# A change to a kernel

A Trainium2 kernel in raw Bass. Each change is traced through the code before it is run; then its result is given, and at the end why.

## The inputs

From the reference program:

~~~python
D_MODEL = 1024
BATCH = 1
SEQ = 512
DEPTH = 2
HEAD_DIM = 64
RET_HEADS = 8
DIL_HEADS = 8
SB_HEADS = D_MODEL // HEAD_DIM
RET_WIDTH = RET_HEADS * HEAD_DIM
DIL_WIDTH = DIL_HEADS * HEAD_DIM
SB_WIDTH = SB_HEADS * HEAD_DIM
HYB_IN = 4 * RET_WIDTH + 3 * DIL_WIDTH
D_FF = 2816
BLOCK = 128
RET_CHUNK = 128
RET_ROPE_THETA = 10000.0
ROPE_THETA = 500000.0
ROPE_DIM = HEAD_DIM // 4
DILATED_PATTERNS = ((128, 1), (512, 4), (2048, 16))
NORM_EPS = 1e-6
GN_EPS = 1e-5
N_EVEN = (DEPTH + 1) // 2
N_ODD = DEPTH // 2
MIX_WIDTH = D_MODEL
POOL_WIDTH = D_MODEL // 2
POOL_WINDOWS = (2, 4, 8, 16)
POOL_GROUPS = len(POOL_WINDOWS)
POOL_GC = POOL_WIDTH // POOL_GROUPS
NSA_HEADS = (MIX_WIDTH - POOL_WIDTH) // HEAD_DIM
KV_GROUPS = 2
HEADS_PER_GROUP = NSA_HEADS // KV_GROUPS
N_BRANCH = 3
CMP_LEN = 32
CMP_STRIDE = 16
SEL_LEN = 64
SEL_TOPN = 16
WINDOW = 512
Q_BLOCK = 128
D_FF_2 = 4 * D_MODEL
ROPE_THETA_2 = 10000.0
EPS = 1e-6
NEG = -1e30
FORCED_SCORE = 1e4
def setup_inputs(seed=0):
    out = dict(first_inputs(seed))
    for name, value in second_inputs(seed + 1).items():
        if name != "x":
            out[name + "_2"] = value
    return out
def setup_inputs(seed=0):
    import zlib
    import numpy as np
    out = dict(_drawn_inputs(seed))
    spreads = {}
    factors = {'ffn1_norm': 3.903,
     'ffn2_norm': 5.185,
     'ret_gn': 6.666,
     'final_norm': 2.67,
     'b_mod_2': 2.736,
     'norm1_2': 6.794,
     'q_norm_2': 8.0,
     'k_norm_2': 8.0}
    for name, (base, spread) in spreads.items():
        noise = np.random.default_rng([zlib.crc32(name.encode()), seed]).standard_normal(out[name].shape)
        drawn = base * np.exp(spread * noise) if base else spread * noise
        out[name] = __import__('jax').numpy.asarray(drawn.astype(out[name].dtype))
    for name, factor in factors.items():
        out[name] = (out[name] * factor).astype(out[name].dtype)
    return out
~~~

## The kernel

This version passes the check below. Parts that the changes do not touch are left out, as marked.

~~~python
from contextlib import ExitStack
import numpy as np
import concourse.bass as bass
from concourse import mybir
P = 128
SEQ = 512
D = 1024
KC = D // P
TB = SEQ // P
HD = 64
DEPTH = 2
D_FF = 2816
D_FF_2 = 4096
RET_W = 512
SLAB = 2048
FF_CHUNKS = D_FF // P
FF2_HALF = D_FF_2 // P // 2
N_CMP, CMP_LEN, CMP_STRIDE = 31, 32, 16
# ... lines 19 to 26 left out
RADD = bass.bass_isa.ReduceOp.add
CONST_COLS = {}
PARAM_COLS = {}
def layout(table, items):
    at = 0
    for name, width in items:
# ... lines 33 to 47 left out
class Cursor:
    def __init__(self):
        self.slab = 0
        self.proj = 0
        self.outp = 0
        self.outs = 0
        self.norm = 0
# ... lines 55 to 57 left out
        self.bcasts = 0
        self.hnorms = 0
        self.order = range(KC)
        self.fresh = False
        self.pending_split = None
        self.late_split = None
        self.pending = None
        self.swiglus = 0
        self.deferred = False
# ... lines 67 to 75 left out
        self.sb = 0
# ... lines 77 to 82 left out
        self.begun = 0
# ... lines 84 to 89 stand in the diff
    pairs = (hi - lo) // 2
# ... lines 91 to 99 left out
def hybrid_stack_kernel(nc, A, out, stop=None):
# ... lines 101 to 174 left out
    with ExitStack() as ctx:
        place = [16512]
        def sb(name, shape, dt=F32, at=None):
            words = int(np.prod(shape[1:]))
            offset = place[0] if at is None else at
            t = nc.alloc_sbuf_tensor_at(name, shape, dt, offset=offset)
            if at is None:
                place[0] += (words * 4 + 31) // 32 * 32
            return t
        def sem(name):
            return ctx.enter_context(nc.semaphore(name))
        xT = sb("xT", [P, KC, SEQ])
        raw = sb("raw", [P, 2, SLAB])
        w_hi = sb("w_hi", [P, 2, SLAB], F32R)
        w_lo = sb("w_lo", [P, 2, SLAB], F32R)
        h_at = place[0]
        h_hi = sb("h_hi", [P, KC, SEQ], F32R)
        h_lo_at = place[0]
        h_lo = sb("h_lo", [P, KC, SEQ], F32R)
# ... lines 194 to 199 left out
        nbuf = sb("nbuf", [P, 2, SEQ])
        rstd = sb("rstd", [P, SEQ])
        m_in = sb("m_in", [P, 2, D])
        m_acc = sb("m_acc", [P, D])
        consts = sb("consts", [P, N_CONST])
        params = sb("params", [P, N_PARAM])
        mods = sb("mods", [P, DEPTH * 48])
        gmod = sb("gmod", [P, DEPTH, 2, KC])
        c_act = sb("c_act", [P, KC])
        gates = sb("gates", [P, TB, 24])
        small = sb("small", [P, 64])
        rcol = sb("rcol", [P, TB])
        r_both = small[:, 32:32 + TB]
# ... lines 213 to 220 left out
        cm_s = sb("cm_s", [P, 2, 32])
        pool_w = rstd[:, :].rearrange("p (g d) -> p g d", g=4)
        w2 = sb("w2", [P, 2, HD])
        hid = sb("hid", [P, 2, 32])
# ... lines 225 to 234 stand in the diff
        def PR(name, i, n=1):
            at, _ = PARAM_COLS[name]
            return params[:, at + i:at + i + n]
        s = {}
# ... lines 239 to 245 stand in the diff
            "att_y", "sb_z", "sb_abs", "sb_e", "sb_ln", "sb_sp", "sb_msk", "sb_sum",
            "sb_cut", "sb_a", "sb_exp", "sb_o", "sb_y", "pl_sum", "pl_tail", "pl_x", "pl_mm", "gate_t",
            "gate_sig", "cm_w", "cm_kp", "cm_h", "cm_act", "cm_o", "cm_k", "kd_copy", "cb_s", "cb_sm",
            "cb_sub", "cb_exp", "cb_t", "cb_pt", "cb_mix", "cb_o", "cb_w", "cb_y", "nh_mm", "nh_t", "nh_v", "oq_hi", "oq_lo", "oq_mm", "oq_x", "mod_silu", "mod_mul", "mod_add", "mod_red",
# ... lines 250 to 255 left out
        X_PARTS = (0, 2, 5, KC)
# ... lines 257 to 272 left out
        def part_hi(eng, i, part, parts):
            if part == 0:
                eng.wait_ge(w_loaded[i % 2], i * 16 + (32 - 16 * (i % 2)))
                eng.wait_ge(s["slab_used"], i - 1)
            cols = slice(part * SLAB // parts, (part + 1) * SLAB // parts)
            ins = eng.copy(w_hi[:, i % 2, cols], raw[:, i % 2, cols])
            if part == parts - 1:
                ins.then_inc(s["w_hi_done"], 1)
        def part_lo(eng, i, part, parts):
            if part == 0:
                eng.wait_ge(s["w_hi_done"], i + 1)
            cols = slice(part * SLAB // parts, (part + 1) * SLAB // parts)
            ins = eng.tensor_tensor(w_lo[:, i % 2, cols], raw[:, i % 2, cols], w_hi[:, i % 2, cols].bitcast(F32), ALU.subtract)
            if part == parts - 1:
                ins.then_inc(s["w_lo_done"], 1)
# ... lines 288 to 298 left out
        def proj_piece_T(pe, e, bank, piece, inc, soon=None):
# ... lines 300 to 307 left out
            if inc:
                mm.then_inc(s["slab_used"], 1)
# ... lines 310 to 319 stand in the diff
                mm = pe.matmul(ps[qk_rows(o), 1], PR("ones", 0, HD), act[:, 2 * j + o], start=(j == 0), stop=(j == 3),
                               skip_group_check=True)
            if j == 3:
                mm.then_inc(s["sums_done"], 1)
                c.sq += KC
        def pe_two_sums(pe, c, i):
            pe.wait_ge(s["sq_done"], c.sq + 2 * max(i, 3) + 2)
            for o in range(2):
                mm = pe.matmul(ps[qk_rows(o), 1], PR("ones", 0, HD), act[:, 8 * o + i], start=(i == 0), stop=(i == KC - 1),
                               skip_group_check=True)
            if i == KC - 1:
                mm.then_inc(s["sums_done"], 1)
                c.sq += 2 * KC
        def pe_fold(pe, c, col, n):
            pe.wait_ge(s["sums_copied"], c.norm)
            for b in range(TB):
                mm = pe.matmul(ps[:, 0, n * b:n * b + n], rstd[:, b * P:(b + 1) * P], PR("col_d", col, n),
                               start=(b == 0), stop=(b == TB - 1), skip_group_check=True)
            mm.then_inc(s["ssq_done"], 1)
        def pe_bcast(pe, c, of=rcol, bank=1, chain=6):
            c.chain += chain
            if c.norm == 1:
                pe.wait_ge(s["consts_loaded"], 16)
            pe.wait_ge(s["norm_chain"], c.chain)
            for b in range(TB):
                mm = pe.transpose(ps[:, bank, b * P:(b + 1) * P], of[:, b:b + 1].to_broadcast([P, P]), C("ident"))
            mm.then_inc(s["bcast_done"], 1)
        def pe_first_proj(pe, c):
            first = c.norm == 1
            if first:
# ... lines 350 to 360 stand in the diff
                    for n, (a, b) in enumerate(THREE):
                        mm = pe.matmul(ps[:, bank + piece], wbuf[a][:, c.slab % 2, at:at + P], hbuf[b][:, k],
# ... lines 363 to 368 stand in the diff
                elif c.deferred and i == (7 if first else 4):
                    pe_sums(pe, c, 3)
                elif c.deferred and i == 6 and not first:
                    pe_fold(pe, c, 0, 1)
            if first:
                c.soon = lambda: pe_fold(pe, c, 0, 1)
                c.mid = lambda: pe_bcast(pe, c)
            elif c.deferred:
                c.soon = lambda: pe_bcast(pe, c)
# ... lines 378 to 389 stand in the diff
            def step(j, e):
                pe.wait_ge(s["w_lo_done"], j + (s0 + 1))
                if not isinstance(j, int) or q0 + j >= 2:
                    pe.wait_ge(s["evac_act"], j + (q0 - 1))
                    pe.wait_ge(s["evac_dve"], j + (q0 - 1))
                bank = 4 + 2 * ((q0 + e) % 2)
                if kind == "G":
                    wbuf, hbuf = (w_hi, w_lo), (h_hi, h_lo)
# ... lines 398 to 534 left out
        def pe_outp(pe, c, n, after="act"):
# ... lines 536 to 595 left out
        def beside_proj(eng, c, n, last, step_work, split, a_split=None):
# ... lines 597 to 617 left out
        def a_split_hi(eng, c, j, e, ahead=0):
# ... lines 619 to 624 left out
        def a_split_lo(eng, c, j, e, ahead=0):
# ... lines 626 to 670 left out
                eng.tensor_tensor(xc, x, C(cos, 0, width), ALU.mult).then_inc(s["rope_cos"], 1)
# ... lines 672 to 691 left out
        def dve_hn_factor(eng, c, m, w, col, upto=None, eps=EPS):
# ... lines 693 to 890 left out
        def link(eng, ins, also=None):
            name = "dve_chain" if eng is nc.vector or "Vector" in type(eng).__name__ else "act_chain"
            if also is not None:
                name = also
            links[name] = links.get(name, 0) + 1
            ins.then_inc(s[name], 1)
            eng.wait_ge(s[name], links[name])
        @block.sync
        def _(sp):
# ... lines 900 to 926 left out
            for pi, ph in enumerate(phases):
# ... lines 928 to 973 left out
                elif ph[0] == "rope" and not decays_asked:
                    decays_asked = True
                    sp.wait_ge(s["x_ready"], KC * sum(q[0] == "outp" for q in phases[:pi]))
                    sp.dma_start(scr[:, 0:8], A["decays"].rearrange("h p t -> p h t")).then_inc(s["dec_loaded"], 16)
                elif ph[0] == "nsa_pre" and ph[2] == 0:
                    l = ph[1]
                    before = phases[:pi]
                    sp.wait_ge(s["x_ready"], KC * sum(q[0] == "outp" for q in before))
                    for g in range(2):
                        rows_g = slice(g * HD, g * HD + HD)
# ... lines 984 to 991 stand in the diff
# ... lines 992 to 1015 left out
        def norm_gain(ph, k):
            if ph[2] is None:
                return PR("norms", ph[1] * KC + k)
            return gmod[:, ph[2][0], ph[2][1] // 3, k:k + 1]
# ... lines 1020 to 1066 left out
        def evac_projection(ph, i, bank, mine):
            src = ps[:, bank + mine]
            if ph[0] == "retention":
                return act[:, 8 + i + 4 * mine], src
            if ph[0] == "projT":
                return act[:, ph[3] + 2 * i + mine], src
            src = src.rearrange("p (a n) -> p a n", a=2)
            two = slice(2 * mine, 2 * mine + 2)
            if ph[2][0] == 1536:
                return nsa_v[:, two], src
            v = ret_v if ph[2][0] in (1024, 3072, 3328) else head_v
            i += ph[3]
            return v[:, two, 256 * i:256 * i + 256], src
        STEPS = ("rope", "group_norm", "turn", "nsa_pre", "nsa")
        LATE = (("dilated",), STEPS + ("retention", "dilated"))
        def beside_projection(eng, c, ph, last, split, mine, name, next_ph=None, only=None):
            for i in range(len(ph[2])) if only is None else [only]:
                eng.wait_ge(s["slab_used"], c.slab + 1)
                bank = 4 + 2 * (c.proj % 2)
                then_split = False
# ... lines 1087 to 1093 stand in the diff
                    c.late_split = lambda n=c.slab: split(eng, n + 2, n)
                if ph[0] == "projG":
                    if mine == 0:
                        eng.copy(gates_T, ps[0:24, bank]).then_inc(s[name], 1)
# ... lines 1098 to 1103 stand in the diff
                elif ph[0] in ("projT", "retention") and mine == 1:
                    eng.wait_ge(s["rstd_done"], c.rstds)
                    for piece in range(2):
                        dst, src = evac_projection(ph, i, bank, piece)
                        scale = ph[4] if ph[0] == "projT" and ph[4] is not None and i < 2 else 1.0
                        ins = eng.scalar_tensor_tensor(dst, src, scale, rstd[:, :], ALU.mult, ALU.mult)
                    ins.then_inc(s[name], 1)
                elif ph[0] == "projV" and mine == 0:
                    eng.wait_ge(s["rstd_done"], c.rstds)
                    for b in range(TB):
                        dst, src = evac_projection(ph, i, bank, b // 2)
                        ins = eng.mul(dst[:, b % 2], src[:, b % 2], rcol[:, b:b + 1])
                    ins.then_inc(s[name], 1)
                else:
                    if c.proj:
                        eng.wait_ge(s[name], c.proj)
# ... lines 1120 to 1125 stand in the diff
            if c.late_split:
                c.late_split()
            c.late_split = None
        def wait_projections(eng, c):
            eng.wait_ge(s["evac_act"], c.proj)
            eng.wait_ge(s["evac_dve"], c.proj)
        @block.tensor
        def _(pe):
# ... lines 1134 to 1138 left out
            for ph in phases:
                if ph[0] == "norm":
                    c.norm += 1
# ... lines 1142 to 1164 stand in the diff
                    pe_proj(pe, c, len(ph[2]) - c.begun, "T")
# ... lines 1166 to 1172 left out
                elif ph[0] == "rope":
                    pe.wait_ge(s["evac_dve"], c.proj - 1)
# ... lines 1175 to 1334 left out
                elif ph[0] == "nsa":
# ... lines 1336 to 1362 left out
                    def pool(i):
                        if i not in POOL_UNITS:
# ... lines 1365 to 1370 stand in the diff
                                  ).then_inc(s["pl_mm"], 1)
                    pe_attention(pe, c, nsa_spec, pool)
                elif ph[0] == "nsa_pre":
# ... lines 1374 to 1383 left out
                        pe_hn_sum(pe, c, [k_cmp[:, 1, 0:N_CMP]], 16)
# ... lines 1385 to 1391 stand in the diff
                        c.begun = 1
# ... lines 1393 to 1440 left out
        def _(eng):
# ... lines 1442 to 1445 left out
            eng.copy(w_hi[:, 0, half], raw[:, 0, half]).then_inc(s["first_hi"], 1)
            eng.wait_ge(s["in_loaded"], 16)
            c.pending_split = lambda: split_hi(eng, 1, 1)
            for pi, ph in enumerate(phases):
                last = pi == last_slabs
                if ph[0] == "norm":
# ... lines 1452 to 1459 stand in the diff
                        elif i in X_PARTS:
                            if i == X_PARTS[1]:
# ... lines 1462 to 1500 stand in the diff
                elif ph[0] == "proj":
                    def work(j, e, bank, split):
                        q = c.proj + e
                        eng.wait_ge(s["slab_used"], j + (c.slab + 1))
# ... lines 1505 to 1507 left out
                        if ph[1] == "swiglu":
                            eng.wait_ge(s["gate_normed"], j + (c.proj - c.relus + 1))
                            eng.activation(stage[:, q % 2, 0:SEQ], stage[:, q % 2, 0:SEQ], ACT.Silu
                                           ).then_inc(s["evac_act"], 1)
                        else:
                            eng.wait_ge(s["ff_scaled"], j + (c.ffs + 1))
                            for piece in range(2):
                                half = stage[:, q % 2, piece * SEQ:(piece + 1) * SEQ]
                                at = bass.ds(j * 2 + (c0 + piece), 1)
                                ins = eng.activation(half, half, ACT.Relu, bias=f_bias[:, c.mod[0], at])
                            ins.then_inc(s["evac_act"], 1)
                        if split and begins:
                            split()
# ... lines 1521 to 1527 stand in the diff
                    beside_proj(eng, c, n, last, work, split_hi, a_split_hi)
# ... lines 1529 to 1587 left out
                elif ph[0] == "stick":
# ... lines 1589 to 1622 left out
                    for v in range(16):
# ... lines 1624 to 1626 left out
                        if half == 0:
# ... lines 1628 to 1634 stand in the diff
                                        eng.wait_ge(s["nh_mm"], p // 2 + 1)
                                    for b in range(2):
                                        t = 2 * (p % 2) + b
                                        ins = eng.mul(m_v[:, t, 256 * (p // 2 - 2):256 * (p // 2 - 1)],
                                                      ps[:, 6 + p % 2, b * 256:(b + 1) * 256], rcol[:, t:t + 1])
                                    ins.then_inc(s["nh_v"], 1)
                                if p % 2:
                                    split_hi(eng, s0 + p // 2 + 2, s0 + p // 2)
                        else:
                            if v == 1:
                                eng.wait_ge(s["slab_used"], s0)
# ... lines 1646 to 1727 left out
        def _(eng):
# ... lines 1729 to 1763 stand in the diff
                    eng.wait_ge(s["mod_col"], 16 * (g + 1))
                    of_l = slice(l * 48, l * 48 + 48)
                    eng.tensor_tensor(mods[:, of_l], mods[:, of_l], PR("b_mod", l * 48, 48), ALU.add
                                      ).then_inc(s["mod_bias"], 1)
                    eng.wait_ge(s["mod_bias"], l + 1)
                    for half in range(2):
                        scale = mods[:, l * 48 + (3 * half + 1) * KC:l * 48 + (3 * half + 2) * KC]
                        eng.tensor_scalar(gmod[:, l, half], scale, 1.0, None, ALU.add).then_inc(s["gmod_one"], 1)
                        eng.wait_ge(s["gmod_one"], 2 * l + half + 1)
# ... lines 1773 to 1788 stand in the diff
            ff_bias(1, 0)
            eng.wait_ge(s["consts_loaded"], 16)
            sums = [m_in[:, 0, 0:SEQ], m_in[:, 1, 0:SEQ]]
            n_sum = n_tail = 0
            for pi, ph in enumerate(phases):
# ... lines 1794 to 1797 left out
                for g, win in enumerate(POOL_WINDOWS):
# ... lines 1799 to 1816 left out
                    eng.wait_ge(s["pl_tail"], n_tail)
# ... lines 1818 to 1824 stand in the diff
        def _(eng):
            c = Cursor()
            eng.memset(nbuf[:, 0], 0.0).then_inc(s["zeroed"], 1)
# ... lines 1828 to 1835 left out
            def scale(g, bank):
                dve_hn_scale(eng, c, act[:, g], ps[:, bank], PR("ret_gn", g))
                eng.wait_ge(s["hn_done"], c.hn)
                eng.wait_ge(s["ret_gate"], 1)
                eng.tensor_tensor(act[:, g], act[:, g], act[:, 16 + g], ALU.mult).then_inc(s["ret_y"], 1)
            for pi, ph in enumerate(phases):
                last = pi == last_slabs
# ... lines 1843 to 1874 stand in the diff
                    def factor(mean, to):
                        link(eng, eng.tensor_scalar(ms, mean, EPS, None, ALU.add), "norm_chain")
                        c.roots += 1
                        eng.wait_ge(s["rms_done"], c.roots)
                        link(eng, eng.reciprocal(y, y), "norm_chain")
                        link(eng, eng.tensor_tensor(u, ms, y, ALU.mult), "norm_chain")
# ... lines 1881 to 1889 stand in the diff
                        if n == 0:
                            eng.wait_ge(s["consts_loaded"], 16)
                        c.bcasts += 1
                    else:
                        means = ps[:, 0, 0:2 * TB].rearrange("p (b a) -> p a b", a=2)
                        factor(means[:, 0], rcol[:, :])
                        link(eng, eng.tensor_tensor(ss, rcol[:, :], rcol[:, :], ALU.mult), "norm_chain")
                        link(eng, eng.tensor_tensor(ss, ss, means[:, 1], ALU.mult), "norm_chain")
                        factor(ss, r_both)
# ... lines 1899 to 1910 stand in the diff
                                eng.wait_ge(s["h_lo_done"], KC * m + i - 1)
                            eng.scalar_tensor_tensor(nbuf[:, i % 2], xT[:, k], gmod[:, l, part // 3, k:k + 1], ps[:, 1],
                                                     ALU.mult, ALU.mult).then_inc(s["h_full"], 1)
                        def low(i):
                            k = c.order[i]
                            at = l * 48 + part * KC + k
                            eng.wait_ge(s["h_hi_done"], KC * m + i + 1)
                            eng.scalar_tensor_tensor(h_lo[:, k], nbuf[:, i % 2], mods[:, at:at + 1],
                                                     h_hi[:, k].bitcast(F32), ALU.add, ALU.subtract
                                                     ).then_inc(s["h_lo_done"], 1)
                        full(0)
                        for i in range(KC):
# ... lines 1923 to 1936 stand in the diff
                    def work(j, e, bank, split):
# ... lines 1938 to 1940 left out
                        if ph[1] == "swiglu":
                            eng.wait_ge(s["slab_used"], j + (c.slab + 1))
                            eng.tensor_tensor(st[:, 0:SEQ], ps[:, bank], rstd[:, :], ALU.mult).then_inc(s["gate_normed"], 1)
                            eng.tensor_tensor(st[:, SEQ:], ps[:, bank + 1], rstd[:, :], ALU.mult).then_inc(s["up_normed"], 1)
# ... lines 1945 to 1949 left out
                            eng.tensor_tensor(dst, st[:, 0:SEQ], st[:, SEQ:], ALU.mult).then_inc(s["evac_dve"], 1)
# ... lines 1951 to 1959 left out
                            eng.tensor_tensor(dst, st, st, ALU.mult).then_inc(s["evac_dve"], 1)
# ... lines 1961 to 2052 left out
                elif ph[0] == "dilated":
# ... lines 2054 to 2057 left out
                    def hook(i):
# ... lines 2059 to 2062 left out
                        elif 5 <= i < 9:
# ... lines 2064 to 2067 left out
                            if i == 8:
                                eng.wait_ge(s["slab_used"], c.slab)
                                eng.wait_ge(s["evac_dve"], c.proj - 1)
                                eng.sem_inc(s["evac_dve"], 1)
# ... lines 2072 to 2077 left out
                elif ph[0] == "stick":
                    half = ph[1]
                    u0, s0 = 16 * half, c.slab
                    q_at, k_at, _, y_at = sb_homes(1)
# ... lines 2082 to 2088 stand in the diff
                        pair, J = sb_unit(u)
# ... lines 2090 to 2282 left out
        at, width = CONST_COLS[name]
# ... lines 2284 to 2339 left out
    cols = []
# ... lines 2341 to 2372 left out
    A = {n: nc.dram_tensor(f"in_{n}", a.shape, mybir.dt.from_np(a.dtype), kind="ExternalInput").ap()
         for n, a in arrays.items()}
# ... lines 2375 to 2378 left out
~~~

## The check

Each version is built for the chip and then run in the instruction-level simulator with its race detector on. The run must end, and the outputs must be finite and agree with the reference within bounds. A version can fail by a data race, a semaphore race, a deadlock, NaN or inf, wrong values, a read of memory that it has not written, or a refusal by the build. The simulator fills memory that was never written with NaN and refuses most reads of bytes that still belong to an earlier tile.

## Change 1, to the kernel above

~~~diff
--- before.py
+++ after.py
@@ -84,6 +84,12 @@
         self.gates = 0
         self.mod = None
         self.rstds = 0
+        self.kinds = 1
+        self.rewrite = False
+        self.first_scaled = False
+        self.scaled = 0
+        self.rewrites = 0
+        self.final = None
         self.mods = 0
         self.ffs = 0
 def first_then_pairs(eng, lo, hi, step):
@@ -225,10 +231,11 @@
         k_cmp = sb("k_cmp", [P, 2, 32])
         v_cmp = sb("v_cmp", [P, 2, 4 * HD])
         f_bias = sb("f_bias", [P, DEPTH, 2 * FF2_HALF])
+        n_bias = sb("n_bias", [P, DEPTH * 2])
         p_cmp = nbuf[:, :, :].rearrange("p a t -> p (a t)").rearrange("p (i h n) -> p i h n", i=TB, h=8)
         assert place[0] <= 229368, place[0]
         ps = ctx.enter_context(nc.psum_tensor("ps", [P, 8, SEQ], F32))
-        mod_rows = nc.dram_tensor("mod_rows", (DEPTH * 10, D), F32, kind="Internal").ap()
+        mod_rows = nc.dram_tensor("mod_rows", (DEPTH * 11, D), F32, kind="Internal").ap()
         def C(name, lo=0, n=None):
             at, width = CONST_COLS[name]
             return consts[:, at + lo:at + (width if n is None else lo + n)]
@@ -239,7 +246,7 @@
         for name in [
             "in_loaded", "first_loaded", "first_hi", "first_lo", "zeroed", "consts_loaded", "bank_done", "bcast_done", "gate_normed", "norm_chain", "x_final", "w_hi_done",
             "w_lo_done", "slab_used", "evac_act", "evac_dve", "a_hi_done", "a_lo_done", "up_normed", "x_ready",
-            "sq_done", "sums_done", "sums_copied", "ssq_done", "rms_done", "rstd_done", "h_full", "h_hi_done", "h_lo_done", "rope_cos",
+            "sq_done", "sums_done", "sums_copied", "ssq_done", "rms_done", "rstd_done", "h_full", "u_used", "gm_joined", "scaled", "pool_loaded", "h_hi_done", "h_lo_done", "rope_cos",
             "rope_rot", "rope_sin", "rope_done", "hn_sq", "hn_sum", "hn_ms", "hn_rms", "hn_chain", "hn_bcast",
             "hn_done", "dv_half", "ff_scaled", "bias_col", "bias_done", "dec_loaded", "ret_s", "ret_p", "ret_o", "ret_copy", "ret_mean", "ret_cen", "ret_gate",
             "ret_y", "att_s", "att_max", "att_exp", "att_t", "att_pt", "att_o", "att_rec", "att_r", "att_rc", "att_w",
@@ -310,10 +317,6 @@
         def keep_warm(pe, bank, n=1):
             for _ in range(n):
                 pe.matmul(ps[:, bank], h_hi[:, 7, 0:P], h_hi[:, 7], start=True, stop=True)
-        def keep_warm_by_weights(pe, c, n):
-            pe.wait_ge(s["w_lo_done"], c.slab + 1)
-            for _ in range(n):
-                pe.matmul(ps[:, 2], w_hi[:, c.slab % 2, 0:P], w_hi[:, c.slab % 2, 0:SEQ], start=True, stop=True)
         def pe_sums(pe, c, j):
             pe.wait_ge(s["sq_done"], c.sq + (4, 4, 6, 8)[j])
             for o in range(2):
@@ -350,11 +353,9 @@
                 pe.wait_ge(s["first_lo"], 1)
             else:
                 pe.wait_ge(s["w_lo_done"], c.slab + 1)
-            bank = 4 + 2 * (c.proj % 2)
-            wbuf, hbuf = (w_hi, w_lo), (h_hi, h_lo)
-            for i, k in enumerate(c.order):
-                if first and i == KC // 2:
-                    pe.wait_ge(s["w_lo_done"], 1)
+            def chunk(i, k):
+                bank = 4 + 2 * (c.proj % 2)
+                wbuf, hbuf = (w_hi, w_lo), (h_hi, h_lo)
                 pe.wait_ge(s["h_lo_done"], KC * (c.hnorms - 1) + max(i, 1) + 1)
                 for piece in range(2):
                     at = k * 256 + piece * P
@@ -363,6 +364,29 @@
                                        start=(i == 0 and n == 0), stop=(i == KC - 1 and n == 2))
                 if i == KC - 1:
                     mm.then_inc(s["slab_used"], 1)
+                elif not c.deferred and not c.rewrite:
+                    mm.then_inc(s["u_used"], 1)
+            for i, k in enumerate(c.order):
+                if first and i == KC // 2:
+                    pe.wait_ge(s["w_lo_done"], 1)
+                chunk(i, k)
+                if c.deferred:
+                    pass
+                elif c.kinds == 2:
+                    if i in (0, 2):
+                        for j in range(2 * i, 2 * i + 4):
+                            pe_two_sums(pe, c, j)
+                    elif i == 3:
+                        pe_fold(pe, c, 1, 2)
+                    elif i == 6:
+                        pe_bcast(pe, c, r_both, 1, 15)
+                elif i == 1:
+                    for j in range(4):
+                        pe_sums(pe, c, j)
+                elif i == 2:
+                    pe_fold(pe, c, 0, 1)
+                elif i == 4:
+                    pe_bcast(pe, c)
                 if c.deferred and i == (4 if first else 2):
                     for j in range(3):
                         pe_sums(pe, c, j)
@@ -378,12 +402,26 @@
             c.fresh = False
             c.slab += 1
             c.proj += 1
+            if c.deferred:
+                return 1
+            c.hnorms += 1
+            c.rewrite = True
+            pe.wait_ge(s["w_lo_done"], c.slab + 1)
+            pe.wait_ge(s["evac_act"], c.proj - 1)
+            pe.wait_ge(s["evac_dve"], c.proj - 1)
+            for i, k in enumerate(c.order):
+                chunk(i, k)
+                if i == 2 and c.kinds == 2:
+                    pe_bcast(pe, c, rcol, 3, 0)
+            c.rewrite = False
+            c.slab += 1
+            c.proj += 1
+            return 2
         def pe_proj(pe, c, n, kind):
             if n == 0:
                 return
             if c.fresh:
-                pe_first_proj(pe, c)
-                n -= 1
+                n -= pe_first_proj(pe, c)
             elif c.outs:
                 pe.wait_ge(s["x_ready"], KC * c.outs)
             s0, q0 = c.slab, c.proj
@@ -984,8 +1022,9 @@
                         sp.dma_start(scr[rows_g, 4:12].rearrange("p a t -> p (a t)").rearrange("p (b l o) -> p b l o", b=2, l=CMP_LEN),
                                      A["cmp_w1_2"][l].rearrange("b (l d) o -> d b l o", d=HD)).then_inc(s["cm_w"], 16)
                         sp.dma_start(w2[rows_g], A["cmp_w2_2"][l].rearrange("b d o -> d b o")).then_inc(s["cm_w"], 16)
-                    sp.wait_ge(s["h_lo_done"], KC * sum(q[0] == "norm" for q in before))
-                    sp.dma_start(pool_w, A["pool_w_2"][l].rearrange("g c d -> c g d")).then_inc(s["cm_w"], 16)
+                elif ph[0] == "nsa_pre" and ph[2] == 1:
+                    sp.wait_ge(s["scaled"], 2 * (ph[1] + 1))
+                    sp.dma_start(pool_w, A["pool_w_2"][ph[1]].rearrange("g c d -> c g d")).then_inc(s["pool_loaded"], 16)
             sp.wait_ge(s["x_ready"], KC * sum(ph[0] == "outp" for ph in phases))
             sp.dma_start(out, xT[:, :, :]).then_inc(s["stored"], 16)
             sp.wait_ge(s["stored"], 16)
@@ -1087,7 +1126,7 @@
                 if split is None:
                     pass
                 elif i < len(ph[2]) - 1 or next_ph not in LATE[mine]:
-                    then_split = mine == 1 and i == len(ph[2]) - 1 and next_ph == "stick"
+                    then_split = mine == 1 and (c.first_scaled or i == len(ph[2]) - 1 and next_ph == "stick")
                     if not then_split:
                         split(eng, c.slab + 2, c.slab)
                 else:
@@ -1098,6 +1137,23 @@
                     else:
                         eng.wait_ge(s[name], c.proj)
                         eng.sem_inc(s[name], 1)
+                elif c.first_scaled and mine == 1:
+                    eng.wait_ge(s["rstd_done"], c.rstds)
+                    for piece in range(2):
+                        dst, src = evac_projection(ph, i, bank, piece)
+                        eng.tensor_tensor(dst, src, rstd[:, :], ALU.mult).then_inc(s["scaled"], 1)
+                    c.scaled += 2
+                    eng.wait_ge(s["scaled"], c.scaled)
+                    eng.sem_inc(s[name], 1)
+                elif c.first_scaled:
+                    l = c.rewrites - 1
+                    eng.wait_ge(s["bias_col"], 32)
+                    for piece in range(2):
+                        dst, _ = evac_projection(ph, i, bank, piece)
+                        eng.wait_ge(s["scaled"], c.scaled + piece + 1)
+                        ins = eng.activation(dst, dst, ACT.Identity, bias=n_bias[:, 2 * l + piece:2 * l + piece + 1])
+                    ins.then_inc(s[name], 1)
+                    c.scaled += 2
                 elif not c.deferred:
                     dst, src = evac_projection(ph, i, bank, mine)
                     (eng.copy if mine == 0 else eng.tensor_copy)(dst, src).then_inc(s[name], 1)
@@ -1120,6 +1176,10 @@
                     eng.sem_inc(s[name], 1)
                 if then_split:
                     split(eng, c.slab + 2, c.slab)
+                if c.final:
+                    c.final()
+                    c.final = None
+                c.first_scaled = False
                 c.slab += 1
                 c.proj += 1
         def take_late(c):
@@ -1142,23 +1202,7 @@
                     c.hnorms += 1
                     c.deferred = is_deferred(ph)
                     c.fresh = True
-                    if ph[3] is not None:
-                        for i in range(KC):
-                            pe_two_sums(pe, c, i)
-                        keep_warm_by_weights(pe, c, 3)
-                        pe_fold(pe, c, 1, 2)
-                        keep_warm_by_weights(pe, c, 16)
-                        pe_bcast(pe, c, r_both, 1, 15)
-                        pe_bcast(pe, c, rcol, 3, 0)
-                        keep_warm_by_weights(pe, c, 9)
-                    elif not c.deferred:
-                        for j in range(4):
-                            pe_sums(pe, c, j)
-                        keep_warm_by_weights(pe, c, 3)
-                        pe_fold(pe, c, 0, 1)
-                        keep_warm_by_weights(pe, c, 7)
-                        pe_bcast(pe, c)
-                        keep_warm_by_weights(pe, c, 11)
+                    c.kinds = 1 if ph[3] is None else 2
                 elif ph[0] == "proj":
                     pe_proj(pe, c, len(ph[2]), "T")
                 elif ph[0] == "projT":
@@ -1365,6 +1409,8 @@
                             return
                         g = POOL_UNITS.index(i)
                         pe.wait_ge(s["pl_x"], 4 * l + g + 1)
+                        if g == 0:
+                            pe.wait_ge(s["pool_loaded"], 16 * (l + 1))
                         if g >= 2:
                             pe.wait_ge(s["oq_lo"], 8 + 4 * l + g - 1)
                         pe.matmul(ps[:, 2 + g % 2], pool_w[:, g], act[:, 8 + g], start=True, stop=True
@@ -1385,7 +1431,7 @@
                     if step == 1:
                         pe.wait_ge(s["x_final"], KC)
                         pe_hn_sum(pe, c, [nbuf[:, 0], nbuf[:, 1]], 0)
-                        pe.wait_ge(s["cm_w"], 80 * (l + 1))
+                        pe.wait_ge(s["cm_w"], 64 * (l + 1))
                         pe.wait_ge(s["cm_kp"], 2 * (l + 1))
                         w1 = scr[:, 4:12].rearrange("p a t -> p (a t)").rearrange("p (b l o) -> p b l o", b=2, l=CMP_LEN)
                         fill = dense_T(pe, c, 1)
@@ -1452,8 +1498,10 @@
                     n = c.norm
                     c.deferred = is_deferred(ph)
                     c.mod = ph[2] if c.deferred else None
-                    if c.mod:
-                        eng.wait_ge(s["gmod_done"], c.mod[0] + 1)
+                    if ph[3] is not None:
+                        eng.wait_ge(s["gm_joined"], 1)
+                    elif ph[2]:
+                        eng.wait_ge(s["gmod_done"], ph[2][0] + 1)
                     for i, k in enumerate(c.order):
                         if c.outs:
                             eng.wait_ge(s["x_ready"], KC * (c.outs - 1) + i + 1)
@@ -1462,39 +1510,39 @@
                                 eng.wait_ge(w_loaded[0], 32)
                                 eng.copy(w_hi[:, 0, SLAB // 2:], raw[:, 0, SLAB // 2:]).then_inc(s["w_hi_done"], 1)
                             eng.wait_ge(x_loaded[X_PARTS.index(i)], 16)
-                        if c.deferred:
-                            eng.mul(h_hi[:, k], xT[:, k], norm_gain(ph, k)).then_inc(s["h_hi_done"], 1)
+                        eng.mul(h_hi[:, k], xT[:, k], norm_gain(ph, k)).then_inc(s["h_hi_done"], 1)
                         eng.activation(act[:, i], xT[:, k], ACT.Square).then_inc(s["sq_done"], 1)
                         if ph[3] is not None:
                             eng.activation(act[:, 8 + i], xT[:, k], ACT.Square, scale=PR("norms", ph[3] * KC + k)
                                            ).then_inc(s["sq_done"], 1)
-                    parts = c.pending_split and not c.deferred
-                    if c.pending_split and not parts:
+                    if c.pending_split:
                         c.pending_split()
                     c.pending_split = None
                     eng.wait_ge(s["sums_done"], n + 1)
                     eng.copy(rstd[:, :], ps[:, 1]).then_inc(s["sums_copied"], 1)
-                    if parts:
-                        part_hi(eng, c.slab + 1, 0, 2)
                     eng.wait_ge(s["norm_chain"], c.chain + 1)
                     eng.activation(small[:, 52:56], small[:, 48:52], ACT.Sqrt).then_inc(s["rms_done"], 1)
                     if ph[3] is not None:
                         eng.wait_ge(s["norm_chain"], c.chain + 9)
                         eng.activation(small[:, 52:56], small[:, 48:52], ACT.Sqrt).then_inc(s["rms_done"], 1)
                     c.chain += 6 if ph[3] is None else 15
-                    if parts:
-                        part_hi(eng, c.slab + 1, 1, 2)
-                    if c.deferred:
-                        eng.wait_ge(s["bcast_done"], c.bcasts + 1)
-                        eng.copy(rstd[:, :], ps[:, 1]).then_inc(s["rstd_done"], 1)
-                        c.rstds += 1
-                    else:
+                    eng.wait_ge(s["bcast_done"], c.bcasts + 1)
+                    eng.copy(rstd[:, :], ps[:, 1]).then_inc(s["rstd_done"], 1)
+                    c.rstds += 1
+                    if not c.deferred:
+                        c.hnorms += 1
+                        c.first_scaled = True
                         for i, k in enumerate(c.order):
                             eng.wait_ge(s["h_full"], c.mods + i + 1)
+                            if i < KC - 1:
+                                eng.wait_ge(s["u_used"], (KC - 1) * c.rewrites + i + 1)
+                            else:
+                                eng.wait_ge(s["slab_used"], c.slab + 1)
                             at = ph[2][0] * 48 + ph[2][1] * KC + k
                             eng.activation(h_hi[:, k], nbuf[:, i % 2], ACT.Identity, bias=mods[:, at:at + 1]
                                            ).then_inc(s["h_hi_done"], 1)
                         c.mods += KC
+                        c.rewrites += 1
                     c.bcasts += 1 if ph[3] is None else 2
                     c.norm += 1
                     c.hnorms += 1
@@ -1521,7 +1569,7 @@
                     n = len(ph[2])
                     c0 = ph[2][0][2] // P
                     if c.mod:
-                        eng.wait_ge(s["bias_col"], 64 * (c.mod[0] + 1))
+                        eng.wait_ge(s["bias_col"], 16 + 64 * (c.mod[0] + 1))
                     if c.proj == 0:
                         eng.activation(c_act[:, :], PR("c", 0, KC), ACT.Silu).then_inc(s["mod_silu"], 1)
                     c.relus = c.proj - c.swiglus
@@ -1628,7 +1676,7 @@
                             for p in nh_ended(v):
                                 if 4 <= p < 8:
                                     if p == 4:
-                                        eng.wait_ge(s["bias_done"], 1)
+                                        eng.wait_ge(s["bias_done"], 2)
                                     if p % 2:
                                         eng.wait_ge(s["slab_used"], s0 + p // 2 + 1)
                                     else:
@@ -1729,35 +1777,44 @@
             loaded = [sem_mod_even, sem_mod_odd]
             eng.wait_ge(s["in_loaded"], 16)
             eng.wait_ge(s["mod_silu"], 1)
-            def accumulate(g, src, col):
+            def accumulate(g, src, col, width=D, rows_of=1):
                 def load_rows(k):
-                    eng.dma_start(m_in[:, k % 2], src(k)).then_inc(loaded[k % 2], 16)
+                    dst = m_in[:, k % 2, 0:width]
+                    if rows_of > 1:
+                        dst = dst.rearrange("p (l c) -> p l c", l=rows_of)
+                    eng.dma_start(dst, src(k)).then_inc(loaded[k % 2], 16)
+                def scale(dst, k):
+                    step = width // rows_of
+                    for r in range(rows_of):
+                        cols = slice(r * step, r * step + step)
+                        ins = eng.tensor_scalar(dst[:, cols], m_in[:, k % 2, cols], col(k, r), None, ALU.mult)
+                    ins.then_inc(s["mod_mul"], 1)
                 load_rows(0)
                 load_rows(1)
                 for k in range(KC):
                     n = g * KC + k
                     eng.wait_ge(loaded[k % 2], 16 * (n // 2 + 1))
+                    acc, rows_in = m_acc[:, 0:width], m_in[:, k % 2, 0:width]
                     if k == 0:
-                        eng.tensor_scalar(m_acc[:, :], m_in[:, 0], col(0), None, ALU.mult).then_inc(s["mod_mul"], 1)
+                        scale(acc, 0)
                         eng.wait_ge(s["mod_mul"], n + 1)
                     else:
-                        eng.tensor_scalar(m_in[:, k % 2], m_in[:, k % 2], col(k), None, ALU.mult
-                                          ).then_inc(s["mod_mul"], 1)
+                        scale(rows_in, k)
                         eng.wait_ge(s["mod_mul"], n + 1)
-                        eng.tensor_tensor(m_acc[:, :], m_acc[:, :], m_in[:, k % 2], ALU.add).then_inc(s["mod_add"], 1)
+                        eng.tensor_tensor(acc, acc, rows_in, ALU.add).then_inc(s["mod_add"], 1)
                         eng.wait_ge(s["mod_add"], g * (KC - 1) + k)
                     if k + 2 < KC:
                         load_rows(k + 2)
-                eng.partition_all_reduce(m_in[:, 0], m_acc[:, :], P, RADD).then_inc(s["mod_red"], 1)
+                eng.partition_all_reduce(m_in[:, 0, 0:width], m_acc[:, 0:width], P, RADD).then_inc(s["mod_red"], 1)
                 eng.wait_ge(s["mod_red"], g + 1)
-                eng.dma_start(mod_rows[g:g + 1, :], m_in[0:1, 0]).then_inc(s["mod_row"], 16)
+                eng.dma_start(mod_rows[g:g + 1, 0:width], m_in[0:1, 0, 0:width]).then_inc(s["mod_row"], 16)
                 eng.wait_ge(s["mod_row"], 16 * (g + 1))
             for g in range(DEPTH * 6):
                 l, part = g // 6, g % 6
                 if g == 4:
                     eng.wait_ge(s["x_ready"], 2 * KC)
                 accumulate(g, lambda k: A["w_mod_2"][l, k * P:(k + 1) * P, part * D:(part + 1) * D],
-                           lambda k: c_act[:, k:k + 1])
+                           lambda k, r: c_act[:, k:k + 1])
                 eng.dma_start(mods[:, g * KC:(g + 1) * KC], mod_rows[g].rearrange("(k p) -> p k", p=P),
                               allow_slow_non_contiguous=True).then_inc(s["mod_col"], 16)
                 if part == 5:
@@ -1773,16 +1830,25 @@
                         ins = eng.tensor_tensor(gmod[:, l, half], gmod[:, l, half],
                                                 PR("norms", (7 + 2 * l + half) * KC, KC), ALU.mult)
                     ins.then_inc(s["gmod_done"], 1)
+            def slab_bias(g, b):
+                accumulate(g, lambda k: A["w_in_2"][:, k * P:(k + 1) * P, 1024:1280].rearrange("l p c -> p l c"),
+                           lambda k, r: mods[:, r * 48 + k:r * 48 + k + 1], DEPTH * 256, DEPTH)
+                eng.dma_start(n_bias[:, :], mod_rows[g, 0:DEPTH * 256].rearrange("(k p) -> p k", p=P),
+                              allow_slow_non_contiguous=True).then_inc(s["bias_col"], 16)
+                eng.wait_ge(s["bias_col"], 16 * (b + 1))
+                eng.sem_inc(s["bias_done"], 1)
             def ff_bias(l, part):
                 b = 4 * l + part
+                b += b > 0
                 accumulate(DEPTH * 6 + b, lambda k: A["w_ff1_2"][l, k * P:(k + 1) * P, part * D:(part + 1) * D],
-                           lambda k: mods[:, l * 48 + 3 * KC + k:l * 48 + 3 * KC + k + 1])
+                           lambda k, r: mods[:, l * 48 + 3 * KC + k:l * 48 + 3 * KC + k + 1])
                 eng.dma_start(f_bias[:, l, part * KC:(part + 1) * KC],
                               mod_rows[DEPTH * 6 + b].rearrange("(k p) -> p k", p=P),
                               allow_slow_non_contiguous=True).then_inc(s["bias_col"], 16)
                 eng.wait_ge(s["bias_col"], 16 * (b + 1))
                 eng.sem_inc(s["bias_done"], 1)
             ff_bias(0, 0)
+            slab_bias(DEPTH * 6 + 1, 1)
             eng.wait_ge(s["x_ready"], KC * 5)
             for part in range(1, 4):
                 ff_bias(0, part)
@@ -1818,7 +1884,7 @@
                     eng.tensor_tensor(u, mean, u, ALU.subtract).then_inc(s["pl_x"], 1)
                     eng.wait_ge(s["pl_x"], 4 * l + g + 1)
                 if l == 0:
-                    eng.wait_ge(s["h_lo_done"], KC * 8)
+                    eng.wait_ge(s["h_lo_done"], KC * 9)
                     for part in range(1, 4):
                         ff_bias(1, part)
         @block.vector
@@ -1843,32 +1909,30 @@
                 if ph[0] == "norm":
                     n = c.norm
                     c.deferred = is_deferred(ph)
-                    if c.deferred:
-                        if ph[2]:
-                            eng.wait_ge(s["gmod_done"], ph[2][0] + 1)
-                        c.rstds += 1
-                        def low(i, k):
-                            eng.wait_ge(s["h_hi_done"], KC * c.hnorms + i + 1)
-                            eng.scalar_tensor_tensor(h_lo[:, k], xT[:, k], norm_gain(ph, k),
-                                                     h_hi[:, k].bitcast(F32), ALU.mult, ALU.subtract
-                                                     ).then_inc(s["h_lo_done"], 1)
-                        for i, k in enumerate(c.order):
-                            if c.pending:
-                                c.pending(i)
-                            if n == 0 and i == X_PARTS[1] + 1:
-                                eng.wait_ge(s["w_hi_done"], 1)
-                                rest = slice(SLAB // 2, SLAB)
-                                eng.tensor_tensor(w_lo[:, 0, rest], raw[:, 0, rest], w_hi[:, 0, rest].bitcast(F32),
-                                                  ALU.subtract).then_inc(s["w_lo_done"], 1)
-                            if i:
-                                low(i - 1, c.order[i - 1])
-                        low(KC - 1, c.order[KC - 1])
-                    elif c.pending:
-                        for i in range(KC):
+                    if ph[2]:
+                        eng.wait_ge(s["gmod_done"], ph[2][0] + 1)
+                    if ph[3] is not None:
+                        eng.tensor_tensor(gmod[:, 0, 0], gmod[:, 0, 0], PR("norms", ph[3] * KC, KC), ALU.mult
+                                          ).then_inc(s["gm_joined"], 1)
+                        eng.wait_ge(s["gm_joined"], 1)
+                    c.rstds += 1
+                    def low(i, k):
+                        eng.wait_ge(s["h_hi_done"], KC * c.hnorms + i + 1)
+                        eng.scalar_tensor_tensor(h_lo[:, k], xT[:, k], norm_gain(ph, k), h_hi[:, k].bitcast(F32),
+                                                 ALU.mult, ALU.subtract).then_inc(s["h_lo_done"], 1)
+                    for i, k in enumerate(c.order):
+                        if c.pending:
                             c.pending(i)
+                        if n == 0 and i == X_PARTS[1] + 1:
+                            eng.wait_ge(s["w_hi_done"], 1)
+                            rest = slice(SLAB // 2, SLAB)
+                            eng.tensor_tensor(w_lo[:, 0, rest], raw[:, 0, rest], w_hi[:, 0, rest].bitcast(F32),
+                                              ALU.subtract).then_inc(s["w_lo_done"], 1)
+                        if i:
+                            low(i - 1, c.order[i - 1])
+                    low(KC - 1, c.order[KC - 1])
                     c.pending = None
-                    parts = c.pending_split and not c.deferred
-                    if c.pending_split and not parts:
+                    if c.pending_split:
                         c.pending_split()
                     c.pending_split = None
                     ms, y, u, ss = (small[:, 48 + 4 * a:52 + 4 * a] for a in range(4))
@@ -1881,9 +1945,6 @@
                         link(eng, eng.tensor_tensor(u, u, y, ALU.mult), "norm_chain")
                         link(eng, eng.tensor_scalar(u, u, -0.5, 1.5, ALU.mult, ALU.add), "norm_chain")
                         link(eng, eng.tensor_tensor(to, y, u, ALU.mult), "norm_chain")
-                    if ph[3] is not None:
-                        eng.wait_ge(s["gmod_done"], 1)
-                        link(eng, eng.tensor_tensor(gmod[:, 0, 0], gmod[:, 0, 0], PR("norms", ph[3] * KC, KC), ALU.mult))
                     eng.wait_ge(s["ssq_done"], n + 1)
                     if ph[3] is None:
                         factor(ps[:, 0, 0:TB], rcol[:, :])
@@ -1899,12 +1960,12 @@
                         link(eng, eng.tensor_tensor(r_both, r_both, rcol[:, :], ALU.mult), "norm_chain")
                         c.bcasts += 1
                     if not c.deferred:
+                        c.hnorms += 1
                         m = c.hnorms
                         l, part = ph[2]
-                        if parts:
-                            part_lo(eng, c.slab + 1, 0, 2)
+                        c.first_scaled = True
+                        c.rewrites += 1
                         eng.wait_ge(s["bcast_done"], c.bcasts)
-                        eng.wait_ge(s["gmod_done"], l + 1)
                         def full(i):
                             k = c.order[i]
                             if i >= 2:
@@ -1923,14 +1984,14 @@
                             if i + 1 < KC:
                                 full(i + 1)
                             low(i)
-                        if parts:
-                            part_lo(eng, c.slab + 1, 1, 2)
                         if ph[3] is not None:
                             c.bcasts += 1
-                            eng.wait_ge(s["bcast_done"], c.bcasts)
-                            for k in range(KC):
-                                eng.scalar_tensor_tensor(xT[:, k], xT[:, k], PR("norms", ph[3] * KC + k), ps[:, 3],
-                                                         ALU.mult, ALU.mult).then_inc(s["x_final"], 1)
+                            def final(gain=ph[3] * KC, bcasts=c.bcasts):
+                                eng.wait_ge(s["bcast_done"], bcasts)
+                                for k in range(KC):
+                                    eng.scalar_tensor_tensor(xT[:, k], xT[:, k], PR("norms", gain + k), ps[:, 3],
+                                                             ALU.mult, ALU.mult).then_inc(s["x_final"], 1)
+                            c.final = final
                     c.norm += 1
                     c.hnorms += 1
                 elif ph[0] == "proj":
@@ -2082,7 +2143,7 @@
                     y_at *= half
                     if half == 0:
                         wait_projections(eng, c)
-                        eng.wait_ge(s["bias_done"], 1)
+                        eng.wait_ge(s["bias_done"], 2)
                     ahead = 1 + half
                     def sb_softplus(v):
                         u = u0 + v
~~~

### Trace

1. Hunks in order.
 - Cursor gains counters.
 - `n_bias` [P,4] is added, and `mod_rows` grows to 22 rows.
 - Semaphores `u_used`, `gm_joined`, `scaled` and `pool_loaded` are added, and the weight warmers are removed.
 - `pe_first_proj` interleaves sums (bank 1), fold (bank 0) and broadcast (bank 1, bank 3) into the first slab, then runs a second slab.
 - The sync queue loads `pool_w` (over `rstd`) after `scaled`.
 - The first-slab evacuation multiplies by `rstd` on DVE and adds `n_bias` on ACT.
 - ACT and DVE write h twice in non-deferred norms.
 - `bias_done` goes 1 to 2, `bias_col` gains 16, and `cm_w` goes 80 to 64.
 - Pool's `accumulate` gets widths and `slab_bias` is added.
 - `h_lo_done` goes KC*8 to KC*9.
 - `x_final` work moves into `c.final`.

2. Algebra. The first pass has h = x·gain, with gain = `gmod[:, l, part//3]`. The slab gives W·h; DVE multiplies it by `rstd`, and ACT adds W·shift. For the norm with `ph[3]`, DVE multiplies `gmod[:,0,0]` by the final gain before the loop and increments `gm_joined`; ACT waits for 1 before reading. Bank 1 then holds `r_both`, the product of both roots. The result equals the old one.

3. h counters. Suppose a non-deferred norm has index m. PE raises `c.hnorms` to m+1 and waits 8m+2, 8m+2, 8m+3 … 8m+8. Before the rewrite it is m+2, giving 8(m+1)+2 … 8(m+1)+8. DVE's first `low` waits `h_hi_done` 8m+i+1. After `c.hnorms += 1`, `m = c.hnorms` and the second pass waits 8(m+1)+i+1. ACT and DVE add one more at the end. All three agree.

4. Does ACT overwrite h while PE reads it? First-pass chunks 0..6 increment `u_used`, and chunk 7 increments `slab_used`. ACT at i=0 waits 7·rewrites+1, at i=3 7·rewrites+4, at i=7 `slab_used >= c.slab+1`. Each increment sits on the chunk's last matmul, and the Trainium skill's TensorE page says matmuls complete in program order. DVE's h_lo[k] write follows `h_hi_done`, itself behind `u_used`. DVE's first-pass read of h_hi[k] precedes PE's chunk through `h_lo_done`. Closed on all three sides.

5. Is there a cycle inside the first slab? For one kind, i=1 needs all squares, which ACT emits with no wait on this slab. i=2 folds after `sums_copied`; before it ACT runs `pending_split` for slab s+1, whose shown hi wait is `slab_used >= s`, already reached. DVE finishes eight `low`s, then its split, then `ssq_done`. i=4 broadcasts after six chain steps. Chunks 5..7 need only first-pass `h_lo_done`. For two kinds: sums j=0..3 at i=0, j=4..7 at i=2, fold at 3, broadcast at 6 with chain 15. The DVE chain counts 6+1+1+6+1 = 15, and ACT waits at +1 and +9. It moves.

6. Rewrite slab. PE has `c.proj = q+1` and waits both evacuations at q, so the slab two back is out of its bank; the first slab's own evacuation is not needed. ACT and DVE can therefore finish the rewrite before evacuating. The rcol broadcast at i=2 goes to bank 3; `final` waits its `bcast_done` count, captured after the increment. The return value 2 needs a phase with at least two slabs; the phase list is left out.

7. Evacuation. DVE waits `rstd_done`, writes both pieces and counts `scaled` 1, 2 (then 3, 4). It waits for its own count before `sem_inc` on `evac_dve`. ACT waits `scaled` for each piece before the in-place Identity, and `evac_act` rises on the last. Only DVE touches banks 4..7 here. The deferred DVE split for slab s+2 still runs, after the evacuation.

8. Pool. Order is g=0..11, `ff_bias(0,0)` g=12 b=0, `slab_bias` g=13 b=1, then 14, 15, 16, `ff_bias(1,0)` b=5 g=17, up to b=8 g=20. The loaded, `mod_mul`, `mod_add`, `mod_red` and `mod_row` counts run with consecutive g, and row 20 < 22. `bias_col` after b=1 is 32, as ACT waits; after layer 0 it is 80 = 16+64, and after layer 1 it is 144 = 16+128. Layout: row entry l·256+piece·128+p lands in column 2l+piece, the column ACT reads. The scalar `mods[:, r*48+k]` is part 0, the shift, for both layers, loaded before. In `scale` two operations write disjoint columns and the second increments. Each Q7 core works through its own 16 partitions in instruction order, so the second's completion covers the first.

9. Could ACT's `bias_col` 32 hang? `slab_bias` precedes Pool's `x_ready >= KC*5`, and its earlier wait is 2·KC. `stick` waits `bias_done` 2, reached on the same terms, so `m_v` over `m_in` remains guarded if they alias; that layout is left out.

10. `pool_w`. Its DMA waits `scaled >= 2(l+1)`, after DVE's last shown read of `rstd`; ACT's copy is before that through `rstd_done`. PE waits `pool_loaded` 16(l+1) at g=0. `cm_w` now receives 2 groups × 2 transfers = 64 per layer in the shown lines, plausibly the old 80 less the moved one. `h_lo_done` KC*9 accounts for one extra pass by layer 0's feed-forward norm.

11. Bank 1 has a new pair of readers. After the broadcast ACT runs `eng.copy(rstd[:, :], ps[:, 1])`, and DVE after `wait_ge(s["bcast_done"], c.bcasts)` runs `full(0)`, also reading `ps[:, 1]`. Nothing orders them: DVE waits `rstd_done` only in the evacuation. By the Trainium skill's PSUM page, two engines reading one bank and quadrant collide on silicon, reads included. As a data hazard there is none, since neither writes. PE's next bank-1 write follows both. Whether the simulator's detector counts two reads is not shown; this stays open as the main risk.

12. `x_final`. DVE scales xT after the first slab's evacuation; all first-pass xT reads by ACT and DVE are earlier, and the rewrite's xT reads are DVE's own. PE waits `x_final >= KC` before `nsa_pre` sums. Bank 3's later PE writers shown come after that.

13. Build. ACT's bias is a [P,1] slice, Pool touches no PSUM, and new access patterns step partitions in dim 0 only. `n_bias` costs 32 bytes against the assertion; the total cannot be formed.

14. Weighing. Counts, values and overwrites close. The riskiest overwrite is ACT's second `h_hi` write, closed by `wait_ge(s["u_used"], (KC - 1) * c.rewrites + i + 1)`. The one open fault is the read-read overlap on bank 1, which would be reported as B if counted; next come unseen phase lengths. The forecast is a pass, with that reservation.

Verdict before the run: it passes the check (chance of passing: 64 in 100).

### Result

The version failed with a data race.

~~~text
PsumBankConflict: PSUM bank conflict (core 0): Activation READ(ps) and the earlier DVE READ(ps) both use PSUM bank 1, partitions 0-31, and nothing orders them: the earlier instruction is DVE instruction #1150 and engine Activation is only synchronized with DVE instructions through #1148.
Prior Instruction I-17149 : DVE TensorScalarPtr out=[dt.float32@nbuf_59_set+512:[[1024, 128], [1, 512]]] in=[dt.float32@xT_49_set+2048:[[4096, 128], [1, 512]], dt.float32@gmod_66_set+4:[[32, 128], [1, 1]], dt.float32@ps_set+512:[[4096, 128], [1, 512]]] op0=AluOpType.mult reverse0=False op1=AluOpType.mult reverse1=False apply_transpose=False is_tensor_scalar_addr=False is_scalar_tensor_tensor=True is_tensor_tensor_scan=False negate_second_output=False  update:S[h_full]++1
Current Instruction I-12272 : ACT TensorCopy wait:S[bcast_done]>=7 out=[dt.float32@rstd_60_set:[[512, 128], [1, 512]]] in=[dt.float32@ps_set+512:[[4096, 128], [1, 512]]]  update:S[rstd_done]++1
~~~

## Trying a fix

Step 11 found this: the DVE read #1150 is `full` at k=4 (`gmod_66_set+4`, `ps_set+512` being bank 1), and the Activation read is the copy into `rstd`, waiting only for `bcast_done` 7. DVE must wait for `rstd_done` before `full(0)`.

~~~diff
--- before.py
+++ after.py
@@ -1967,4 +1967,5 @@
                         c.rewrites += 1
                         eng.wait_ge(s["bcast_done"], c.bcasts)
+                        eng.wait_ge(s["rstd_done"], c.rstds)
                         def full(i):
                             k = c.order[i]
~~~

DVE raises `c.rstds` once per norm and ACT raises `rstd_done` once per norm, so the count is exact and every `full` follows the copy. ACT issues that copy before its first `h_full` wait, so no cycle arises. Bank 3 is read by DVE alone in the printed lines. The remaining risk is a second fault that the early stop hid, such as the in-place evacuation or a left-out user of the reordered buffers. Chance of passing: 77 in 100.

The patched version passed the check.

The pass confirms that the wait on `rstd_done` orders the reported pair and that no second fault shows in the check; the patched version was not run on a chip. The patch cures the fault: the copy is complete before any `full` reads `ps[:, 1]`. It gives up only the overlap that collided. The `bcast_done` wait kept beside it adds nothing, since the copy already waits for that count.

## Why change 1 failed

The Trainium skill's PSUM page decides the case: two engines on one bank and quadrant collide, reads included, and colliding readers mostly get wrong data. A chip would be harmed whenever the two reads overlap, and both start from the same broadcast. Before the change the copy stood under `if c.deferred` and `full` under `if not c.deferred`, so one norm never had both readers.

The trace in hindsight. Step 11 found the exact pair and the missing order, then went wrong in saying "As a data hazard there is none, since neither writes". The PSUM page it cited says colliding readers mostly get wrong data. It also left open "Whether the simulator's detector counts two reads", which the printed check does not say and the message then settled. Step 14 kept the pair as "The one open fault" yet forecast a pass, although the missing order was certain from the printed code and the page calls it a hardware error.

Step 10 is also wrong in attributing KC*9 to "layer 0's feed-forward norm". `slab_bias` uses `w_in_2` and, as step 8 itself found, the part 0 shift, and `gmod_66_set+4` in the message lies in layer 0, half 0, so the extra pass belongs to layer 0's mixing norm. That does not alter the verdict, and the patched version passed with KC*9 unchanged. Step 1 places the bank 3 broadcast in the first slab, but `pe_bcast(pe, c, rcol, 3, 0)` stands in the loop of the second slab, as step 6 has it; this does not touch the fault either.

To carry over. When a change lets one engine access a PSUM bank in a branch where another engine already accesses the same bank and quadrant, check that a semaphore orders the two. A shared wait on the producer orders neither reader against the other, and two reads that overlap in time collide as well.
